# A change to a kernel

A Trainium2 kernel in Tile. Each change is traced through the code before it is run; then its result is given, and at the end why.

## The inputs

From the reference program:

~~~python
D_MODEL = 1024
BATCH = 1
SEQ = 256
DEPTH = 2
HEAD_DIM = 64
A_HEADS = 8
A_KV_HEADS = 2
A_GROUP = A_HEADS // A_KV_HEADS
A_WINDOW = 128
A_BLOCK = 128
A_BAND_BLOCKS = 3
B_HEADS = 8
GRID_W = 64
B_MAX_ROWS = 8
B_WIN_C = 16
B_QBLOCK_C = 16
B_KBAND_C = 32
FFN_HIDDEN = -(-8 * D_MODEL // (3 * 256)) * 256
ROPE_THETA = 10000.0
EPS = 1e-6
NEG = -1e30
A_Q_W = A_HEADS * HEAD_DIM
A_KV_W = A_KV_HEADS * HEAD_DIM
B_W = B_HEADS * HEAD_DIM
IN_WIDTHS = [A_Q_W, A_KV_W, A_KV_W, B_W, B_W, B_W, D_MODEL, D_MODEL]
IN_COLS = sum(IN_WIDTHS)
IN_SPLITS = np.cumsum(IN_WIDTHS)[:-1].tolist()
N_HEADS_A = 8
HEAD_DIM_A = 64
D_A = N_HEADS_A * HEAD_DIM_A
ATTN_PATTERNS = ((128, 1), (512, 4), (2048, 16))
ATTN_BLOCK = 128
NUM_BUCKETS = 32
MAX_DISTANCE = 2048
N_HEADS_M = 4
HEAD_DIM_M = 128
D_M = N_HEADS_M * HEAD_DIM_M
CONV_K = 4
MLSTM_CHUNK = 128
P_IN = 3 * D_A + 2 * D_M
D_FF = 2816
N_EXPERTS = 8
TOP_K = 2
D_FF_E = 3584
N_DENSE = (DEPTH + 1) // 2
N_MOE = DEPTH // 2
def setup_inputs(seed=0):
    out = dict(first_inputs(seed))
    for name, value in second_inputs(seed + 1).items():
        if name != "x":
            out[name + "_2"] = value
    return out
def setup_inputs(seed=0):
    import zlib
    import numpy as np
    out = dict(_drawn_inputs(seed))
    spreads = {}
    factors = {'attn_norm_g': 7.415,
     'q_norm_a': 8.0,
     'k_norm_a': 8.0,
     'sink_a': 8.0,
     'q_norm_b': 8.0,
     'k_norm_b': 8.0,
     'rel_bias_b': 2.836,
     'rel_bias_2': 3.507,
     'b_gate_2': 8.0,
     'conv_b_2': 8.0,
     'm_norm_g_2': 25.453,
     'router_b_2': 8.0}
    for name, (base, spread) in spreads.items():
        noise = np.random.default_rng([zlib.crc32(name.encode()), seed]).standard_normal(out[name].shape)
        drawn = base * np.exp(spread * noise) if base else spread * noise
        out[name] = __import__('jax').numpy.asarray(drawn.astype(out[name].dtype))
    for name, factor in factors.items():
        out[name] = (out[name] * factor).astype(out[name].dtype)
    return out
~~~

## The kernel

This version passes the check below. Parts that the changes do not touch are left out, as marked.

~~~python
import contextlib
import math
import numpy as np
import concourse.bass as bass
import concourse.tile as tile
from concourse import mybir
F32 = mybir.dt.float32
F32R = mybir.dt.float32r
I32 = mybir.dt.int32
BF16 = mybir.dt.bfloat16
AF = mybir.ActivationFunctionType
ALU = mybir.AluOpType
AX = mybir.AxisListType
S, D, NL, FF, FE, NE = 256, 1024, 2, 2816, 3584, 8
NEG = -1e30
ALPHA = (2.0 * NL) ** 0.25
TWO_PI = 2.0 * math.pi
MAGIC = 12582912.0
_BUFS = {
    "raw": 4, "wh": 5, "wl": 5, "s2": 24, "bc": 2, "tiny": 40, "mm": 4, "ax": 4,
    "taps": 2, "bif": 2, "stats": 2, "rms": 4,
}
_AHEAD = 3
_START = 1
_SEG = [6, 4, 4]
_RANK = [0, 4, 1, 5, 2, 6, 3, 7]
_SMALL = 64
_ROOMS = [_SMALL if r > 3 else 128 for r in _RANK]
_QUADS = 2
_LEAD = 4
_BESIDE = 1
_APART = 4
_WAIT = {"m15": 4, "m16": 2, "x0": 4, "t": 13, "r": 31, "g": 3, "g0": 7, "h": 3, "h2": 2, "y": 3, "p": 2, "a0": 4, "a1": 0, "a2": 2, "q": 9, "k": 6, "b": 11, "s0": 0, "s1": 2, "s2": 5, "s3": 4, "s2x": 4, "s3x": 3, "o": 2, "mix": 3, "u": 5, "x": 3, "n0": 4, "n1": 1, "m0": 4, "m1": 1, "m2": 1, "m3": 0, "m4": 0, "m5": 2, "m6": 3, "m7": 3, "m8": 1, "m9": 4, "m10": 0, "m11": 3, "m12": 0, "m13": 7, "m14": 5}
_THEN = ["0", "1", "2", "3"] + ["raw"] * _BUFS["raw"] + ["xT"]
_CYCLES = [["0", "1", "2", "3", "s2a", "s2b", "s2c"] + _THEN[4:], _THEN]
# ... lines 36 to 42 left out
_WIDE = 8192
_COLS = {}
def _constants():
# ... lines 46 to 48 left out
    early["inv"] = np.tile((10000.0 ** (-np.arange(32, dtype=np.float64) / 32))[None, :], (128, 1))
# ... lines 50 to 58 left out
    cols["iota"] = np.tile(p[None, :] + 1.0, (128, 1))
    cols["fold"] = (p[:, None] % 8 == np.arange(8)[None, :]).astype(float)
    cols["rev8"] = np.tile((8.0 - np.arange(8))[None, :], (128, 1))
    cols["iota2"] = np.tile(p[None, :] % _SMALL + 1.0, (128, 1))
    cols["index8"] = np.tile(np.arange(8.0)[None, :], (128, 1))
    cols["tie8"] = np.tile(np.where(np.arange(8) == 0, 1000.0, -np.arange(8) / 16.0)[None, :], (128, 1))
    cols["rank8"] = np.tile(np.array(_RANK, float)[None, :], (128, 1))
    got = []
    for group, where in ((cols, False), (early, True)):
        at = 0
# ... lines 69 to 73 left out
_CST, _EARLY = _constants()
def _multiplicity():
    p = np.arange(128)[:, None]
    dist = np.concatenate([p - np.arange(128)[None, :], p + 128 - np.arange(256)[None, :]], axis=1)
    c = (
        ((dist >= 0) & (dist <= 128)).astype(int)
        + ((dist >= 0) & (dist <= 512) & (dist % 4 == 0))
        + ((dist >= 0) & (dist <= 2048) & (dist % 16 == 0))
    )
    return np.where(c > 0, np.log(np.maximum(c, 1)), NEG).astype(np.float32)
class _Nothing:
    shape = (128, 1)
    def __getattr__(self, name):
        return self
    def __call__(self, *a, **k):
        return self
    def __getitem__(self, i):
        return self
    def __enter__(self):
        return self
    def __exit__(self, *a):
        return None
    def __gt__(self, o):
        return self
class Weights:
    def __init__(self):
        self.pieces, self.parts = [], []
        self.size = {}
    def add(self, blocks, w, e, raw):
        name = "wpre" if e is None else "wexp"
        per, sub = 2048 // w, 1024 // w
        for i in range(0, len(blocks), per):
            part = blocks[i : i + per]
            n = len(part)
            key = (name, e)
            at = self.size.get(key, 0)
            self.size[key] = at + 128 * n * w
            for j in range(0, n, sub):
                self.parts.append((len(self.pieces), j, min(sub, n - j), raw))
            self.pieces.append((name, e, at, n, w, part))
class Stream:
# ... lines 115 to 118 left out
        self.done, self.held, self.lead, self.free = -1, True, _AHEAD, set()
        self.slots, last, used = [], {}, {}
# ... lines 121 to 134 left out
    def room(self, a, n, w):
        k = self.k
        if a == "raw":
            return [k.tl(k.ring, "raw", [128, n, w])], n
        if a[:2] == "s2":
            return [k.s2(1, 512) for _ in range(n)], 1
        if a == "xT":
            raw = k.tl(k.keep, "xTl", [128, 8, S], F32R).bitcast(F32)
            return [raw.rearrange("p a b -> p (a b)")[:, : n * w].rearrange("p (n w) -> p n w", w=w)], n
        at = 2048 * int(a)
        return [k.wide[:, at : at + n * w].rearrange("p (n w) -> p n w", w=w)], n
    def load(self, upto):
        k = self.k
        while self.loaded < len(self.order.pieces) and (self.loaded < upto if upto else self.slots[self.loaded][1] <= self.done):
# ... lines 149 to 159 left out
            for i, raw in enumerate(tiles):
                step = per if 0 < self.loaded < len(self.order.pieces) - 1 else 1024 // w
                for j in range(0, per, step):
                    k.nc.sync.dma_start(raw[:, j : j + step], src[:, per * i + j : per * i + j + step])
                    if k.between is not None:
                        k.between()
# ... lines 166 to 168 left out
    def ahead(self, upto):
# ... lines 170 to 172 left out
        while self.split < min(upto, len(parts)):
# ... lines 174 to 183 left out
            for i in range(0, m, step):
                h, l = wh[:, i : i + step], wl[:, i : i + step]
                raw = tiles[(j + i) // per][:, (j + i) % per : (j + i) % per + step]
                nc.scalar.copy(h, raw)
                nc.vector.tensor_tensor(l, raw, h.bitcast(F32), op=ALU.subtract)
            self.ready[self.split] = [(wh[:, i], wl[:, i]) for i in range(m)]
            self.split += 1
            if self.split == len(parts) or parts[self.split][0] != p:
                self.gone(p)
    def gone(self, p):
        del self.raw[p]
        self.free.add(p)
        while self.done + 1 in self.free:
            self.done += 1
        self.load(0)
    def next(self):
        self.used += 1
        self.ahead(max(self.used, min(self.used + self.lead, self.over + _BUFS["wh"])))
        return self.ready.pop(self.used - 1)
    def release(self):
        p, _, _, plain = self.order.parts[self.over]
        self.over += 1
        if plain and (self.over == len(self.order.parts) or self.order.parts[self.over][0] != p):
            self.gone(p)
        self.ahead(min(self.used + self.lead, self.over + _BUFS["wh"]))
class Transposed:
    def __init__(self, k, make):
        self.k, self.make = k, make
        self.tiles = None
        self.gens, self.r, self.rh = {}, [None, None], [None, None]
    def parts(self):
        if self.tiles is None:
            k = self.k
            self.tiles = [k.tl(k.keep, tag, [128, 8, S], F32R) for tag in ("xTh", "xTl")]
        return self.tiles
    def feed(self, t, n):
        self.gens[t, n] = None
        self.gens[t, n] = self.k.go(self.make(t, n, self))
    def cut(self, t, n, src):
        hi, lo = (a[:, 4 * n : 4 * n + 4, 128 * t : 128 * t + 128] for a in self.parts())
        self.k.split_T(lambda i: src[:, 128 * i : 128 * i + 128], 4, hi, lo)
    def all(self):
        self.k.finish(*self.gens.values())
    def __call__(self, t, k):
        self.k.finish(self.gens[t, k // 4])
        hi, lo = self.parts()
        return hi[:, k, 128 * t : 128 * t + 128], lo[:, k, 128 * t : 128 * t + 128]
class Kernel:
    def __init__(self, tc, io, upto="all", orders=None):
        self.tc, self.nc, self.io = tc, tc.nc, io
# ... lines 234 to 245 left out
    def tl(self, pool, tag, shape, dt=F32):
        self.uid += 1
        if self.dry:
            return _Nothing()
        return pool.tile(list(shape), dt, tag=tag, name=f"{tag}_{self.uid}", bufs=_BUFS.get(tag, 1))
    def s2(self, *shape, dt=F32):
        return self.tl(self.work, "s2", [128, *shape], dt)
    def row(self, *shape):
        return self.tl(self.work, "bc", [128, *shape])
    def tiny(self, *shape):
        return self.tl(self.small, "tiny", [128, *shape])
    def ax(self, *shape):
        return self.tl(self.psum, "ax", [128, *shape])
    def mm(self, *shape):
        return self.tl(self.psum, "mm", [128, *shape])
    def c(self, name):
        a, b, early = _COLS[name]
        return self.early[:, a:b] if early else self.cst[:, a:b]
    def w(self, name, i=0):
        at, n = _ROOM[name]
        return self.wide[:, at + n * i : at + n * i + n]
    def bcast_row(self, dst, src, queue=None):
        (queue or self.nc.gpsimd).dma_start(dst, src.partition_broadcast(128))
    def go(self, gen):
        self.side.append(gen)
        self.step(gen)
        return gen
    def step(self, gen):
        try:
            next(gen)
        except StopIteration:
            self.side.remove(gen)
    def tick(self):
        self.ticks += 1
        for g in list(self.side):
            if g in self.side:
                self.step(g)
    def wait(self, name):
        for _ in range(_WAIT[name]):
            yield
    def until(self, *gens):
        while any(g in self.side for g in gens):
            yield
    def finish(self, *gens):
        for g in gens:
            while g in self.side:
                self.tick()
    def begin(self, blocks, w=512, e=None, raw=False):
        if self.dry:
            self.order.add(blocks, w, e, raw)
    def parts(self, n, w=512):
        sub = 1024 // w
        for j in range(0, n, sub):
            m = min(sub, n - j)
            yield j, ([(_Nothing(), _Nothing())] * m if self.dry else self.stream.next())
    def used(self):
        if not self.dry:
            self.stream.release()
    def mac(self, out, x, w, first, last):
        nc = self.nc
        (xh, xl), (wh, wl) = x, w
        nc.tensor.matmul(out, xh, wh, start=first, stop=False)
        nc.tensor.matmul(out, xh, wl, start=False, stop=False)
        nc.tensor.matmul(out, xl, wh, start=False, stop=last)
# ... lines 310 to 313 left out
        def part(t, j, blocks):
            if out[t] is None:
                out[t] = self.mm(w)
            for i, b in enumerate(blocks):
                k = j + i
                self.mac(out[t], lhs(t, k), b, k == 0, k == nk - 1)
            if j + len(blocks) == nk:
                done(t, out[t])
            self.tick()
# ... lines 323 to 325 left out
        for _ in range(inner):
# ... lines 327 to 358 left out
    def evac(self, dst, src):
        nc = self.nc
        self.ev += 1
        if self.ev % 2:
            nc.scalar.copy(dst, src)
        else:
            nc.vector.tensor_copy(dst, src)
    def rstd(self, ss, shape, scale, eps):
        nc = self.nc
        r = self.tiny(*shape)
        mh = self.mhalf
        nc.vector.tensor_scalar(r, ss, scale, eps, op0=ALU.mult, op1=ALU.add)
        nc.gpsimd.tensor_tensor(r, r, mh.to_broadcast([128, *shape]), op=ALU.pow)
        return r
    def split_T(self, src, n, hi, lo, scale=None):
        nc = self.nc
        ps = self.ax(n, 128)
        for i in range(n):
            nc.tensor.transpose(ps[:, i], src(i), self.c("ident"))
        if scale is None:
            nc.scalar.copy(hi, ps)
            nc.vector.tensor_tensor(lo, ps, hi.bitcast(F32), op=ALU.subtract)
        else:
            nc.scalar.activation(hi, ps, AF.Copy, scale=scale)
            nc.vector.scalar_tensor_tensor(lo, ps, scale, hi.bitcast(F32), op0=ALU.mult, op1=ALU.subtract)
    def to_T(self, src, n, *dst):
        nc = self.nc
        ps = self.ax(n, 128)
        for i in range(n):
            nc.tensor.transpose(ps[:, i], src(i), self.c("ident"))
        m = n // len(dst)
        for i, d in enumerate(dst):
            self.evac(d, ps[:, m * i : m * i + m, 0 : d.shape[-1]])
    def plain(self, t, n, xT):
        z = slice(512 * n, 512 * n + 512)
        yield from self.wait("p")
        xT.cut(t, n, self.x[t][:, z])
# ... lines 396 to 415 left out
    def normed(self, g, b, routed=False):
        st = [self.tiny(2, 6) for _ in range(2)]
        def f(t, n, xT):
            nc = self.nc
            V = nc.vector
            x = self.x[t]
            V.bn_stats(st[t][:, n], x[:, 512 * n : 512 * n + 512])
            if n == 0:
                yield from self.until_set(xT.gens, (t, 1))
                yield from self.until(xT.gens[t, 1])
                return
            mv = self.tiny(2)
            V.bn_aggr(mv, st[t])
            r = self.rstd(mv[:, 1:2], (1,), 1.0, 1e-5)
            Z = [slice(512 * i, 512 * i + 512) for i in range(2)]
            for z in Z:
                V.scalar_tensor_tensor(x[:, z], x[:, z], mv[:, 0:1], g[:, z], op0=ALU.subtract, op1=ALU.mult)
            for z in Z:
                V.scalar_tensor_tensor(x[:, z], x[:, z], r, b[:, z], op0=ALU.mult, op1=ALU.add)
# ... lines 435 to 442 left out
    def until_set(self, d, key):
        while key not in d:
            yield
    def rope_tables(self):
        nc = self.nc
        pos = self.tiny(2)
        V = nc.gpsimd
        V.tensor_copy(pos, self.pos)
        ang, n, nh, nl, t0 = [self.s2(2, 32) for _ in range(5)]
        def less(a, v):
            V.tensor_scalar(t0, a, v, None, op0=ALU.mult)
            V.tensor_tensor(ang, ang, t0, op=ALU.subtract)
        for t in range(2):
            V.tensor_scalar(ang[:, t], self.c("inv"), pos[:, t : t + 1], None, op0=ALU.mult)
        V.tensor_scalar(n, ang, 1.0 / TWO_PI, MAGIC, op0=ALU.mult, op1=ALU.add)
        V.tensor_scalar(n, n, MAGIC, None, op0=ALU.subtract)
        V.tensor_scalar(nh, n, 1.0 / 4096, MAGIC, op0=ALU.mult, op1=ALU.add)
        V.tensor_scalar(nh, nh, MAGIC, 4096.0, op0=ALU.subtract, op1=ALU.mult)
        V.tensor_tensor(nl, n, nh, op=ALU.subtract)
        rest, parts = TWO_PI, []
        for _ in range(4):
# ... lines 464 to 471 left out
        V.tensor_scalar(n, ang, 1.0 / TWO_PI, MAGIC, op0=ALU.mult, op1=ALU.add)
        V.tensor_scalar(n, n, MAGIC, None, op0=ALU.subtract)
        for v in parts:
            less(n, v)
# ... lines 476 to 487 left out
    def rope_gains(self, g, scale, i):
        V = self.nc.vector
        gc, gs = (self.w("gain", 2 * i + j).rearrange("p (t c) -> p t c", t=2) for j in range(2))
        for half in range(2):
            a = slice(32 * half, 32 * half + 32)
            b = slice(32 - 32 * half, 64 - 32 * half)
            ga = g[:, None, a].to_broadcast([128, 2, 32])
            gb = g[:, None, b].to_broadcast([128, 2, 32])
            V.scalar_tensor_tensor(gc[:, :, a], self.cos, scale, ga, op0=ALU.mult, op1=ALU.mult)
            V.scalar_tensor_tensor(gs[:, :, a], self.sin if half else self.nsin, scale, gb, op0=ALU.mult, op1=ALU.mult)
        return gc, gs
    def head_norm(self, ps, nh, scale):
        nc = self.nc
        v = ps.rearrange("p (h d) -> p h d", d=64)
        q = self.s2(nh, 64)
        ss = self.tiny(nh)
        nc.scalar.activation(q, v, AF.Square, scale=scale)
        nc.vector.reduce_sum(ss, q, axis=AX.X)
        r = self.rstd(ss, (nh,), 1.0 / 64, 1e-6)
        for _ in range(5):
            yield
        nc.vector.scalar_tensor_tensor(q, v, scale, r[:, :, None].to_broadcast([128, nh, 64]), op0=ALU.mult, op1=ALU.mult)
        return q
    def rope(self, qn, nh, gains, t, out):
        V = self.nc.vector
        gc, gs = gains
        sw = self.s2(nh, 64)
        V.tensor_tensor(
            sw.rearrange("p h (two d) -> p h two d", two=2),
            qn.rearrange("p h (two d) -> p h two d", two=2)[:, :, ::-1, :],
            gs[:, t].rearrange("p (two d) -> p two d", two=2)[:, None].to_broadcast([128, nh, 2, 32]),
            op=ALU.mult,
        )
        V.tensor_tensor(qn, qn, gc[:, t, None].to_broadcast([128, nh, 64]), op=ALU.mult)
        V.tensor_tensor(out, qn, sw, op=ALU.add)
    def scores(self, t, h0, q, k, nk):
        ps = [self.ax(2, nk) for _ in range(2)]
        for i in range(2):
            for a in range(2):
                h = h0 + 2 * i + a
                self.nc.tensor.matmul(ps[a][:, i], q(t, h), k(h, nk), start=True, stop=True)
        return ps
    def softmax_quad(self, t, h0, q, k, v, bias, nk, sink, hi, lo, beside):
        nc = self.nc
        V = nc.vector
        nt = nk // 128
        ps = self.scores(t, h0, q, k, nk)
        P = [self.s2(2, nk) for _ in range(2)]
# ... lines 536 to 546 left out
        if sink is not None:
            es = self.tiny(2, 2)
            V.tensor_tensor(es, sink[:, h0 : h0 + 4].rearrange("p (i a) -> p a i", a=2), mx, op=ALU.subtract)
        yield from self.wait("s1")
        for a in range(2):
# ... lines 552 to 560 left out
        PT = []
# ... lines 562 to 577 left out
        nc.scalar.copy(hi[:, z], po)
        V.tensor_tensor(lo[:, z], po, hi[:, z].bitcast(F32), op=ALU.subtract)
    def attention(self, name, deps, q, k, v, bias, nk, sink, y, beside=None, turn=None):
        yield from self.until(*deps())
# ... lines 582 to 585 left out
        live = []
# ... lines 587 to 619 left out
            def hidden(j, t, ps):
                u = self.s2(2, 256)
                if xT.r[t] is None:
                    nc.scalar.activation(u[:, 0], ps[:, 0:256], AF.Silu)
                    nc.vector.tensor_tensor(u[:, 1], ps[:, 256:512], u[:, 0], op=ALU.mult)
                else:
                    nc.scalar.activation(u[:, 0], ps[:, 0:256], AF.Silu, scale=xT.r[t])
                    nc.vector.scalar_tensor_tensor(u[:, 1], ps[:, 256:512], xT.r[t], u[:, 0], op0=ALU.mult, op1=ALU.mult)
                yield from self.wait("u")
                d = self.s2(4, 128, dt=F32R)
                self.split_T(lambda i: u[:, 1, 128 * i : 128 * i + 128], 2, d[:, 0:2], d[:, 2:4])
                uT[j, t] = d
            gens = {}
            def start(j):
                return lambda t, ps: gens.__setitem__((j, t), self.go(hidden(j, t, ps)))
# ... lines 635 to 637 left out
            def lhs(t, k):
                j = done + k // 2
                self.finish(gens[j, t])
                d = uT[j, t]
                return d[:, k % 2], d[:, 2 + k % 2]
            last = done + seg == nj
            for n in range(2):
                def add(t, ps):
                    xs = x[t][:, 512 * n : 512 * n + 512]
                    if done == 0 and first != 1.0:
                        nc.vector.scalar_tensor_tensor(xs, xs, first, ps, op0=ALU.mult, op1=ALU.add)
                    else:
                        nc.vector.tensor_tensor(xs, xs, ps, op=ALU.add)
                    if last:
                        nxt.feed(t, n)
                self.project(lhs, 2 * seg, [(da, di, 512 * n, 512)], add, k0=2 * done, outer=4 if last and n else 0)
            done += seg
    def branches(self, G, which, l):
        V = self.nc.vector
        for br, (wait, y, arr, side) in enumerate(which):
            def lhs(t, k):
                self.finish(wait)
                return y[t][0][:, k], y[t][1][:, k]
            for n in range(2):
                def gated(t, ps):
                    self.finish(*self.late)
                    z = D * side + 512 * n
                    g = G[t][:, z : z + 512]
                    V.scalar_tensor_tensor(g, g, 1.0, ps, op0=ALU.add, op1=ALU.mult)
                    if br:
                        V.tensor_tensor(G[t][:, 512 * n : 512 * n + 512], G[t][:, 512 * n : 512 * n + 512], G[t][:, D + 512 * n : D + 512 * n + 512], op=ALU.add)
                        self.mixed[t, n] = self.go(self.mix(G, t, n))
                self.project(lhs, 4, [(arr, (l,), 512 * n, 512)], gated, outer=2 if br else 0)
    def mix(self, G, t, n):
        yield from self.wait("mix")
        hi, lo = self.s2(4, 128, dt=F32R), self.s2(4, 128, dt=F32R)
        self.split_T(lambda i: G[t][:, 512 * n + 128 * i : 512 * n + 128 * i + 128], 4, hi, lo, scale=0.5)
        self.mixed_T[t, n] = hi, lo
    def mixed_lhs(self, t, k):
        self.finish(self.mixed[t, k // 4])
        hi, lo = self.mixed_T[t, k // 4]
        return hi[:, k % 4], lo[:, k % 4]
    def heads_g(self, l):
        hg = self.w("heads", l)
        self.bcast_row(hg, self.io["heads_g"][l], self.nc.sync)
        return hg
    def first_block(self, l, xT, nxt, heads):
        nc = self.nc
        V = nc.vector
        io = self.io
# ... lines 688 to 695 left out
        G = [self.tl(self.keep, f"gate{t}", [128, 2 * D]) for t in range(2)]
        W = lambda c0, n: [("w_in", (l,), c0, n)]
# ... lines 698 to 701 left out
        def head_gains():
            for _ in range(4):
                yield
            yield from self.until(self.tables)
            gains["q"] = self.rope_gains(hg[:, 0:64], 0.125, 0)
            yield
            gains["k"] = self.rope_gains(hg[:, 64:128], 1.0, 1)
            V.tensor_scalar(gqb, hg[:, 128:192], 0.125, None, op0=ALU.mult)
        ready = self.go(head_gains())
        def prep_q(t, ps):
            qn = yield from self.head_norm(ps, 8, xT.r[t])
            yield from self.until(ready)
            yield
            self.rope(qn, 8, gains["q"], t, qn)
            yield from self.wait("q")
            d = self.s2(4, 128)
            f = qn.rearrange("p h d -> p (h d)")
            self.to_T(lambda i: f[:, 128 * i : 128 * i + 128], 4, d)
            qT[t] = d
        def prep_k(t, ps):
            nc.scalar.activation(va[:, t], ps[:, 128:256], AF.Copy, scale=xT.r[t])
            kn = yield from self.head_norm(ps[:, 0:128], 2, xT.r[t])
            yield
            kd = self.s2(2, 2, 64)
            self.rope(kn, 2, gains["k"], t, kd[:, :, 0])
            V.tensor_copy(kd[:, :, 1], kd[:, :, 0])
            yield from self.wait("k")
            f = kd.rearrange("p h two d -> p h (two d)")
            self.to_T(lambda i: f[:, i], 2, kT[:, :, 128 * t : 128 * t + 128])
        later = lambda f: lambda t, ps: prep.append(self.go(f(t, ps)))
        def keep_v(t, ps):
            vb[t] = self.s2(512)
            nc.scalar.activation(vb[t], ps, AF.Copy, scale=xT.r[t])
# ... lines 735 to 744 left out
        A = self.go(self.attention(
# ... lines 746 to 752 left out
        def prep_b(put, gain):
            def f(t, ps):
                qn = yield from self.head_norm(ps, 8, xT.r[t])
                V.tensor_tensor(qn, qn, gain[:, None].to_broadcast([128, 8, 64]), op=ALU.mult)
                yield from self.wait("b")
                r = qn.rearrange("p h d -> p (h d)")
                self.to_T(lambda i: r[:, 128 * i : 128 * i + 128], 4, *put(t))
            return f
        def put_q(t):
            qT2[t] = self.s2(4, 128)
            return [qT2[t]]
        def put_k(t):
            for i in range(2):
                if i not in kT2:
                    kT2[i] = self.s2(2, S)
            return [kT2[i][:, :, 128 * t : 128 * t + 128] for i in range(2)]
# ... lines 769 to 772 left out
        B = self.go(self.attention(
# ... lines 774 to 780 left out
            def tanh(t, ps):
                nc.scalar.activation(G[t][:, 512 * j : 512 * j + 512], ps, AF.Tanh, scale=xT.rh[t])
# ... lines 783 to 789 left out
            def add(t, ps):
                xs = x[t][:, 512 * n : 512 * n + 512]
                V.tensor_tensor(xs, xs, ps, op=ALU.add)
                xT.feed(t, n)
            self.project(self.mixed_lhs, 8, [("w_out", (l,), 512 * n, 512)], add, outer=4 if n else 0)
        self.ffn(xT, (("w_gate", (l,), 0), ("w_up", (l,), 0)), ("w_down", (l,)), 1.0, nxt)
    def log_sigmoid(self, f, shape):
        nc = self.nc
        V = nc.vector
        e, z, q, p = [self.tiny(*shape) for _ in range(4)]
        V.tensor_scalar(e, f, -1.0, None, op0=ALU.mult)
        V.tensor_tensor(e, e, f, op=ALU.min)
        nc.scalar.activation(e, e, AF.Exp)
        yield
        V.tensor_scalar(z, e, 2.0, None, op0=ALU.add)
        V.reciprocal(z, z)
        V.tensor_tensor(z, z, e, op=ALU.mult)
        V.tensor_tensor(q, z, z, op=ALU.mult)
# ... lines 808 to 813 left out
        V.tensor_tensor(p, p, z, op=ALU.mult)
        V.tensor_scalar(e, f, 0.0, None, op0=ALU.min)
        V.tensor_tensor(e, e, p, op=ALU.subtract)
        yield
        return e
    def conv(self, ps, taps, h, xx, wait):
        nc = self.nc
        V = nc.vector
# ... lines 822 to 829 left out
        V.scalar_tensor_tensor(a, th, 1.0, a, op0=ALU.add, op1=ALU.mult)
        xx[h] = d
    def mlstm(self, l, deps, xx, thz, mg, bif, wif, out):
        nc = self.nc
        V, T = nc.vector, nc.tensor
# ... lines 835 to 896 left out
        V.tensor_copy(b, ps)
        V.tensor_tensor(r, gi, b[:, 0:2], op=ALU.subtract)
        nc.gpsimd.memset(mp[:, 0], 0.0)
        yield from self.wait("m5")
        C, ends = None, []
        for t in range(2):
            z = slice(128 * t, 128 * t + 128)
            mx = self.tiny(4)
            A, W = self.s2(4, 128), self.s2(4, 128)
# ... lines 906 to 918 left out
            for h in range(4):
                T.transpose(ps[:, h], mx[:, h : h + 1].to_broadcast([128, 128]), self.c("ident"))
            V.tensor_tensor(A, self.c("cmaskT")[:, None].to_broadcast([128, 4, 128]), ps, op=ALU.subtract)
            if t == 0:
                V.tensor_tensor(mp[:, 1], b[:, 2], ps[:, :, 127], op=ALU.add)
# ... lines 924 to 928 left out
            if t:
                iw = self.tiny(4)
                V.tensor_tensor(iw, mp[:, 1], mx, op=ALU.subtract)
                nc.scalar.activation(iw, iw, AF.Exp)
            yield from self.wait("m8")
# ... lines 934 to 942 left out
            if t == 0:
                V.tensor_tensor(kt, kt, A[:, :, 127:128].to_broadcast([128, 4, 128]), op=ALU.mult)
                yield from self.wait("m11")
                C = vv[:, 3]
# ... lines 947 to 961 left out
    def mlstm_out(self, t, num, em, thz, mg, out):
        nc = self.nc
        V = nc.vector
# ... lines 965 to 967 left out
        V.tensor_tensor(den, den, em, op=ALU.max)
        V.reciprocal(den, den)
        y = self.s2(4, 128)
        mv, st = self.tiny(4, 2), self.tl(self.small, "stats", [128, 4, 6])
        V.tensor_tensor(y, num[:, :, 0:128], den[:, :, None].to_broadcast([128, 4, 128]), op=ALU.mult)
        for h in range(4):
            V.bn_stats(st[:, h], y[:, h])
            V.bn_aggr(mv[:, h], st[:, h])
        rs = self.rstd(mv[:, :, 1], (4,), 1.0, 1e-5)
        yield from self.wait("m13")
        for h in range(4):
            V.tensor_scalar(y[:, h], y[:, h], mv[:, h, 0:1], rs[:, h : h + 1], op0=ALU.subtract, op1=ALU.mult)
        f = y.rearrange("p h d -> p (h d)")
        V.tensor_tensor(f, f, mg, op=ALU.mult)
        V.scalar_tensor_tensor(f, thz, 1.0, f, op0=ALU.add, op1=ALU.mult)
# ... lines 983 to 986 left out
    def ln_rows(self, l, i):
        g, b = self.row(D), self.row(D)
        self.bcast_row(g, self.io["ln_g"][l, i])
        self.bcast_row(b, self.io["ln_b"][l, i])
        return g, b
    def second_block(self, l, xT):
        nc, io = self.nc, self.io
        V = nc.vector
# ... lines 995 to 1006 left out
            lc = self.s2(384)
            nc.gpsimd.dma_start(lc, io["lc"])
            nc.gpsimd.tensor_tensor(self.bias2, self.bias2, lc[:, None].to_broadcast([128, 8, 384]), op=ALU.add)
        bias = self.bias2
        G = [self.tl(self.keep, f"gate{t}", [128, 2 * D]) for t in range(2)]
        xx, thz, convs, gates = {}, {}, [], []
        def conv(c, ps):
            for i in range(2):
                convs.append(self.go(self.conv(ps[:, i], taps[:, c + i], c + i, xx, None)))
        def tanh_z(t, ps):
            thz[t] = self.s2(512)
            nc.scalar.activation(thz[t], ps, AF.Tanh, scale=0.5)
        def keep_v(t, ps):
            va[t] = self.s2(512)
            self.evac(va[t], ps)
        qT, kT, va = {}, {}, {}
        self.project(xT, 8, [("w_in_2", (l,), 1024, 512)], keep_v, outer=4)
        self.project_T(xT, "w_in_2", l, 1536, conv)
        ym, ya = {}, {}
        M = self.go(self.mlstm(l, convs, xx, thz, mg, bif, wif, ym))
        def keep(dst, scale):
            def f(c, ps):
                d = self.s2(2, S)
                nc.scalar.activation(d, ps, AF.Copy, scale=scale)
                dst[c // 2] = d
            return f
        self.project_T(xT, "w_in_2", l, 0, keep(qT, 0.125))
        self.project_T(xT, "w_in_2", l, 512, keep(kT, 1.0))
        half = lambda h: slice(64 * (h % 2), 64 * (h % 2) + 64)
        pair = lambda h: (h // 4, h // 2 % 2)
        A = self.go(self.attention(
            "a2", lambda: [],
            lambda t, h: qT[h // 4][half(h), h // 2 % 2, 128 * t : 128 * t + 128],
            lambda h, nk: kT[h // 4][half(h), h // 2 % 2, 0:nk],
            lambda h, kt: va[kt][:, 64 * h : 64 * h + 64],
            lambda t, h: bias[:, h, 128 * t : 128 + 256 * t], lambda t: 128 * (t + 1), None, ya, M,
        ))
        self.project(xT, 8, [("w_in_2", (l,), 2048, 512)], tanh_z)
        for n in range(2):
            bg = self.row(D)
            self.bcast_row(bg, io["b_gate"][l, n])
            for j in range(2):
                def gate(t, ps, g, b):
                    V.tensor_tensor(g, ps, b, op=ALU.add)
                    yield
                    nc.scalar.activation(g, g, AF.Tanh, scale=0.5)
                at = D * n + 512 * j
                self.project(
                    xT, 8, [("w_gate_2", (l,), at, 512)],
                    lambda t, ps: gates.append(self.go(gate(t, ps, G[t][:, at : at + 512], bg[:, 512 * j : 512 * j + 512]))),
                )
        if l % 2:
            self.load_router()
        self.mixed, self.mixed_T = {}, {}
        self.late = gates
        self.branches(G, ((A, ya, "w_br_a_2", 0), (M, ym, "w_br_m_2", 1)), l)
        g, b = self.ln_rows(l, 0)
        xT = Transposed(self, self.normed(g, b, l % 2 == 1))
        for n in range(2):
            def add(t, ps):
                xs = x[t][:, 512 * n : 512 * n + 512]
                V.scalar_tensor_tensor(xs, xs, ALPHA, ps, op0=ALU.mult, op1=ALU.add)
                xT.feed(t, n)
            self.project(self.mixed_lhs, 8, [("w_o_2", (l,), 512 * n, 512)], add, outer=4 if n else 0)
        if l % 2 == 0:
            g, b = self.ln_rows(l, 1)
            nxt = Transposed(self, self.normed(g, b))
            self.ffn(xT, (("ffn_w13_2", (l // 2,), 0), ("ffn_w13_2", (l // 2,), FF)), ("ffn_w2_2", (l // 2,)), ALPHA, nxt)
            return nxt
        if self.upto == "pre":
            xT.all()
            for t in range(2):
                nc.sync.dma_start(io["out"][128 * t : 128 * t + 128], x[t])
            return
        self.moe(xT, l)
    def last_norm(self, st, g, b):
        nc = self.nc
        V = nc.vector
        mv, r = [], []
        for t in range(2):
            mv.append(self.tiny(2))
            V.bn_aggr(mv[t], st[t])
            r.append(self.rstd(mv[t][:, 1:2], (1,), 1.0, 1e-5))
        Z = [slice(512 * n, 512 * n + 512) for n in range(2)]
        for t in range(2):
            x = self.x[t]
            for z in Z:
                V.scalar_tensor_tensor(x[:, z], x[:, z], mv[t][:, 0:1], g[:, z], op0=ALU.subtract, op1=ALU.mult)
            for z in Z:
                V.scalar_tensor_tensor(x[:, z], x[:, z], r[t], b[:, z], op0=ALU.mult, op1=ALU.add)
                nc.sync.dma_start(self.io["out"][128 * t : 128 * t + 128, z], x[:, z])
    def load_router(self):
        nc, io = self.nc, self.io
        V = nc.vector
        rw = self.s2(8, 8)
        nc.gpsimd.dma_start(rw, io["router_w"])
        rs = self.tl(self.small, "r_w", [128, 8, 16], F32R)
        nc.scalar.copy(rs[:, :, 0:8], rw)
        V.tensor_tensor(rs[:, :, 8:16], rw, rs[:, :, 0:8].bitcast(F32), op=ALU.subtract)
        rb = self.tl(self.small, "r_b", [16, 1])
        nc.gpsimd.dma_start(rb, io["router_b"])
        self.router = rs, rb
        self.counts = self.tl(self.small, "r_c", [128, 256], BF16)
        nc.gpsimd.tensor_copy(self.counts[:, 0:128], self.c("supper"))
        nc.gpsimd.tensor_copy(self.counts[:, 128:256], self.c("ones"))
    def routed(self, xT):
        nc = self.nc
        T = nc.tensor
        rs, rb = self.router
        ps = self.ax(2, 128)[0:16]
        for i, a in enumerate(xT.parts()):
            for k in range(8):
                T.matmul(ps.rearrange("p t c -> p (t c)"), rs[:, k], a[:, k], start=i == k == 0, stop=i == 1 and k == 7)
        both = self.s2(2, 128)[0:16]
        nc.vector.tensor_scalar(both, ps, rb, None, op0=ALU.add)
        self.logits = self.ax(2, 8)
        for t in range(2):
            T.matmul(self.logits[:, t], both[:, t], self.c("fold")[0:16], start=t == 0, stop=True, skip_group_check=True)
    def split_x(self, t):
        nc = self.nc
        if t == 0:
            self.xh = self.tl(self.keep, "gate0", [128, 2, D], F32R)
            self.xl = self.tl(self.keep, "gate1", [128, 2, D], F32R)
        nc.scalar.copy(self.xh[:, t], self.x[t])
        nc.vector.tensor_tensor(self.xl[:, t], self.x[t], self.xh[:, t].bitcast(F32), op=ALU.subtract)
    def route(self):
        nc = self.nc
        V, T = nc.vector, nc.tensor
        bc = [128, 2, 8]
        rev = self.c("rev8")[:, None].to_broadcast(bc)
        def top(L):
            v, at, oh = self.tiny(2), self.tiny(2), self.tiny(2, 8)
            V.reduce_max(v, L, axis=AX.X)
            V.tensor_tensor(oh, L, v[:, :, None].to_broadcast(bc), op=ALU.is_equal)
            V.tensor_tensor(oh, oh, rev, op=ALU.mult)
            V.reduce_max(at, oh, axis=AX.X)
            V.tensor_tensor(oh, oh, at[:, :, None].to_broadcast(bc), op=ALU.is_equal)
            return v, oh
        keep = lambda n, dt=F32: self.tl(self.small, n, [128, 2, 8], dt)
        gate, sel, key = keep("r_gate"), keep("r_sel", BF16), keep("r_key")
        L = self.tiny(2, 8)
        v1, o1 = top(self.logits)
        V.scalar_tensor_tensor(L, o1, -3e38, self.logits, op0=ALU.mult, op1=ALU.add)
        v2, o2 = top(L)
        V.tensor_tensor(sel, o1, o2, op=ALU.add)
        ps = self.ax(3, 8)
        before, ones = self.counts[:, 0:128], self.counts[:, 128:256]
        T.matmul(ps[:, 0], before, sel[:, 0], start=True, stop=True)
        T.matmul(ps[:, 1], ones, sel[:, 0], start=True, stop=False)
        T.matmul(ps[:, 1], before, sel[:, 1], start=False, stop=True)
        V.scalar_tensor_tensor(key, ps[:, 0:2], 1.0, sel, op0=ALU.add, op1=ALU.mult)
        self.gate, self.key = gate, key
        self.most = self.tl(self.small, "r_most", [128, 1], I32)
        self.which = self.tl(self.small, "r_which", [128, 8], I32)
        self.rooms = self.tl(self.small, "r_rooms", [128, 8])
        self.gates, self.keys = keep("r_gates"), keep("r_keys")
        def rest():
            for _ in range(14):
                yield
            e, w = self.tiny(2), self.tiny(2)
            V.tensor_tensor(e, v2, v1, op=ALU.subtract)
            nc.scalar.activation(e, e, AF.Exp)
            V.tensor_scalar(w, e, 1.0, None, op0=ALU.add)
            V.reciprocal(w, w)
            V.tensor_tensor(e, e, w, op=ALU.mult)
            V.tensor_tensor(o1, o1, w[:, :, None].to_broadcast(bc), op=ALU.mult)
# ... lines 1173 to 1184 left out
            V.tensor_scalar(self.rooms, self.rooms, 128.0, None, op0=ALU.add)
            V.tensor_tensor(over, ps, self.rooms, op=ALU.subtract)
            V.reduce_max(most, over, axis=AX.X)
            V.tensor_scalar(most, most, 256.0, None, op0=ALU.add)
# ... lines 1189 to 1207 left out
    def place(self, i):
        if i not in self.places:
            self.places[i] = self.nc.values_load(
                self.which[0:1, i : i + 1], engines=(mybir.EngineType.SP,), min_val=0, max_val=NE - 1
            )
        return self.places[i]
    def gather(self, key, got, room=128):
        nc = self.nc
        V, T = nc.vector, nc.tensor
# ... lines 1217 to 1219 left out
        yield from self.wait("g0")
        rows = []
        for n in range(2):
            ps = self.ax(512)
            z = slice(512 * n, 512 * n + 512)
            i = 0
            for t in range(2):
                for src in (self.xh, self.xl):
                    T.matmul(ps, oh[:, t], src[:, t, z], start=i == 0, stop=i == 3)
                    i += 1
            rows.append(self.s2(512))
            self.evac(rows[n], ps)
            yield
        if room == 128:
# ... lines 1234 to 1238 left out
        for n in range(2):
            yield from self.wait("g")
            z = slice(4 * n, 4 * n + 4)
            src = lambda i: rows[n][:, 128 * i : 128 * i + 128]
            if room == 128:
                self.split_T(src, 4, both[:, 0, z], both[:, 1, z])
# ... lines 1245 to 1251 left out
    def expert(self, e, got, gate, added, room=128, final=False):
        nc = self.nc
        V, T = nc.vector, nc.tensor
# ... lines 1255 to 1258 left out
        many = room == 128
# ... lines 1260 to 1280 left out
        def hidden(j, ps):
            u = self.s2(2, 256)
            nc.scalar.activation(u[:, 0], ps[:, 0:256], AF.Silu)
            V.tensor_tensor(u[:, 1], ps[:, 256:512], u[:, 0], op=ALU.mult)
            yield from self.wait("h")
            d = self.s2(2, 2, 128, dt=F32R)
            self.split_T(lambda i: u[:, 1, 128 * i : 128 * i + 128], 2, d[:, 0], d[:, 1])
            hT[j] = d
        def scatter(ps, rows):
            yh, yl = self.s2(512, dt=F32R), self.s2(512, dt=F32R)
            nc.scalar.copy(yh, ps)
            V.tensor_tensor(yl, ps, yh.bitcast(F32), op=ALU.subtract)
            yield from self.wait("y")
            for t in range(2):
                for n, z in rows:
                    ps = self.ax(512)
                    kw = {} if many else dict(tile_position=(z.start, 0))
# ... lines 1298 to 1353 left out
                        gens[j] = self.go((hidden if many else hidden_few)(j, ps))
                    self.tick()
                    self.used()
            if many:
                self.free = end
            if final and end:
                total["gen"] = self.go(weighted())
            if y is None:
                y = [self.mm(512) for _ in range(2)] if many else self.ax(512)
            self.begin([(128 * k, [("exp_w2_2", (0,), 512 * n, 512)]) for k in range(2 * done, 2 * (done + seg)) for n in range(2)], e=e, raw=not many)
            for k0, blocks in self.parts(4 * seg):
                for i, b in enumerate(blocks):
                    k, n = 2 * done + (k0 + i) // 2, (k0 + i) % 2
                    self.finish(gens[k // 2 if many else k // 2 | 1])
                    h = hT[k // 2]
                    if many:
                        self.mac(y[n], (h[:, 0, k % 2], h[:, 1, k % 2]), b, k == 0, k == nk - 1)
                    else:
                        z = 64 * n
                        T.matmul(y[z : z + 64], h[:, k % 2], b, start=k == 0, stop=k == nk - 1, tile_position=(0, z))
                if k == nk - 1 and n:
                    if final:
                        gens["y"] = [self.go(scatter_last(y))]
                    elif many:
                        gens["y"] = [self.go(scatter(y[i], [(i, slice(0, 128))])) for i in range(2)]
                    else:
                        gens["y"] = [self.go(scatter(y, [(i, slice(64 * i, 64 * i + 64)) for i in range(2)]))]
                self.tick()
                self.used()
            done += seg
            yield gens.get("y")
    def moe(self, xT, l):
        nc, tc = self.nc, self.tc
        V = nc.vector
        xT.all()
        rest = self.route()
        rows = self.ln_rows(l, 1)
        col = lambda a, e: a[:, :, e : e + 1]
        got = {}
        def gather(*which):
            for e in which:
                if e:
                    yield from self.until(rest)
                yield from self.gather(col(self.keys if e else self.key, e), got[e][1], _ROOMS[e])
        def gathers(*which):
            which = [e for e in which if e < NE]
            gen = gather(*which)
            for e in which:
                got[e] = gen, []
            self.go(gen)
        self.free = True
        gathers(0)
        self.go(rest)
        gathers(1)
        if not self.dry:
            self.stream.held, self.stream.lead = False, _BUFS["wh"]
            self.stream.load(0)
            self.stream.ahead(self.stream.used + self.stream.lead)
            self.stream.lead = _LEAD
        st = [self.tl(self.small, f"r_st{t}", [128, 2, 6]) for t in range(2)]
        last = []
        for e in range(0, NE, 2):
            end = e + 2 == NE
            added = lambda t, n, x: V.bn_stats(st[t][:, n], x)
            first = self.expert(e, got[e], col(self.gates if e else self.gate, e), None, _ROOMS[e])
            second = self.expert(e + 1, got[e + 1], col(self.gates, e + 1), added, _ROOMS[e + 1], end)
            for i in range(len(_SEG)):
                last = next(first)
                if i + 1 == len(_SEG):
                    gathers(e + 2, e + 3)
                    if end:
                        over = nc.values_load(self.most[0:1, 0:1], min_val=0, max_val=2 * S)
                next(second)
            self.finish(*last)
        self.finish(*self.side)
        with tc.If(over > 256):
            V.tensor_tensor(self.key, self.key, self.rooms[:, None, :].to_broadcast([128, 2, 8]), op=ALU.subtract)
            with tc.For_i(0, NE) as e, self.again(e):
                got = []
                self.free = True
                gen = self.go(self.gather(col(self.key, 0), got))
                for last in self.expert(-1, (gen, got), col(self.gate, 0), None):
                    pass
                self.finish(*last)
                for a in (self.key, self.gate):
                    spare = self.tiny(2, 8)
                    V.tensor_copy(spare, a)
                    V.tensor_copy(a[:, :, 0:7], spare[:, :, 1:8])
            for t in range(2):
                for n in range(2):
                    V.bn_stats(st[t][:, n], self.x[t][:, 512 * n : 512 * n + 512])
        self.last_norm(st, *rows)
    @contextlib.contextmanager
    def again(self, e):
        before = self.order, self.stream
        self.order = self.orders[1]
        self.stream = None if self.dry else Stream(self, self.order, e)
        yield
        self.order, self.stream = before
    def run(self):
        nc, tc, io = self.nc, self.tc, self.io
        with tc.tile_pool(name="keep", bufs=1) as self.keep, tc.tile_pool(name="ring", bufs=1) as self.ring, \
             tc.tile_pool(name="work", bufs=1) as self.work, tc.tile_pool(name="small", bufs=1) as self.small, \
             tc.tile_pool(name="psum", bufs=4, space=bass.MemoryType.PSUM) as self.psum, tc.manual_schedule():
            self.pos = self.tl(self.small, "posi", [128, 2], I32)
            nc.gpsimd.dma_start(self.pos, io["pos"])
            self.wide = self.tl(self.work, "wide", [128, _WIDE])
            self.early = self.w("early")
            self.x = [self.tl(self.keep, f"x{t}", [128, D]) for t in range(2)]
            self.cst = self.tl(self.keep, "cst", [128, _CST.shape[1]])
            g = self.row(D)
            x = io["x"]
            z = [slice(512 * n, 512 * n + 512) for n in range(2)]
            nc.sync.dma_start(self.x[0][:, z[0]], x[0:128, z[0]])
            nc.sync.dma_start(self.cst[:, 0:128], io["cst"][:, 0:128])
            self.between = lambda: self.bcast_row(g[:, z[0]], io["attn_g"][0, z[0]], nc.sync)
            if not self.dry:
                self.stream.load(1)
            nc.sync.dma_start(self.x[0][:, z[1]], x[0:128, z[1]])
            self.bcast_row(g[:, z[1]], io["attn_g"][0, z[1]], nc.sync)
            nc.sync.dma_start(self.x[1], x[128:256])
            if not self.dry:
                self.stream.load(3)
            nc.sync.dma_start(self.early, io["early"])
            nc.sync.dma_start(self.cst[:, 128:], io["cst"][:, 128:])
            heads = [self.heads_g(l) for l in range(NL)]
            self.mhalf = self.tl(self.small, "mhalf", [128, 1])
            nc.gpsimd.memset(self.mhalf, -0.5)
            xT = Transposed(self, self.scaled(g, "x0"))
            xT.feed(0, 0)
            xT.all()
            if not self.dry:
                self.stream.ahead(1)
            xT.feed(0, 1)
            if not self.dry:
                self.stream.lead = _START
                self.stream.ahead(2)
            for n in range(2):
                xT.feed(1, n)
            self.tables = self.go(self.rope_tables())
            for l in range(NL):
                if l + 1 < NL:
                    g = self.row(D)
                    self.bcast_row(g, io["attn_g"][l + 1])
                    nxt = Transposed(self, self.scaled(g))
                else:
                    nxt = Transposed(self, self.plain)
                self.first_block(l, xT, nxt, heads[l])
                xT = nxt
                if self.upto == f"a{l}":
                    xT.all()
                    for t in range(2):
                        nc.sync.dma_start(io["out"][128 * t : 128 * t + 128], self.x[t])
                    return
            for l in range(NL):
                xT = self.second_block(l, xT)
            self.finish(*self.side)
def _bias_b(rb):
    p = np.arange(128)
    rl, qc = p // 64, p % 64
    j = np.arange(6)[None, :, None]
    kc = np.arange(64)[None, None, :]
    dr = j + 5 - rl[:, None, None]
    dc = kc - qc[:, None, None] + 15
    cs = np.clip(qc - 8, 0, 48)[:, None, None]
    valid = (kc >= cs) & (kc < cs + 16) & (j >= 0)
    n = rb.shape[2] * rb.shape[3]
    at = np.where(valid, dr * rb.shape[3] + np.clip(dc, 0, 30), n)
# ... lines 1522 to 1524 left out
def _bias_d(rb):
    p = np.arange(128)[:, None]
    dist = np.concatenate([p - np.arange(128)[None, :], p + 128 - np.arange(256)[None, :]], axis=1)
    d = np.maximum(dist, 0)
    far = np.log(np.maximum(d, 16).astype(np.float32) / np.float32(16)) / np.float32(math.log(128)) * np.float32(16)
    bucket = np.where(d < 16, d, np.minimum(16 + far.astype(np.int32), 31))
    return rb[bucket].transpose(0, 2, 1)
# ... lines 1532 to 1553 left out
_PRE = ("w_in", "w_proj_a", "w_proj_b", "w_out", "w_gate", "w_up", "w_down",
        "w_in_2", "w_gate_2", "w_br_a_2", "w_br_m_2", "w_o_2", "ffn_w13_2", "ffn_w2_2")
def _pack(out, order, inp, name, e):
    for n, at_e, at, nb, w, part in order.pieces:
        if (n, at_e) != (name, e):
            continue
        rows = []
        for k0, cols in part:
            rows.append(np.concatenate([inp[r[0]][r[1]][k0 : k0 + 128, r[2] : r[2] + r[3]] for r in cols], axis=1))
        block = np.concatenate(rows, axis=1)
        out[at : at + block.size] = block.reshape(-1)
def build(inp, upto="all"):
    import concourse.bacc as bacc
    nc = bacc.Bacc("TRN2", target_bir_lowering=False, num_devices=1)
    arrays = _small(inp)
    io = {k: nc.dram_tensor(f"in_{k}", v.shape, mybir.dt.from_np(v.dtype), kind="ExternalInput").ap() for k, v in arrays.items()}
    sizes = {"wpre": (sum(int(np.prod(inp[k].shape)) for k in _PRE),), "wexp": (NE, 3 * D * FE)}
    for k, shape in sizes.items():
        io[k] = nc.dram_tensor(f"in_{k}", shape, F32, kind="ExternalInput").ap()
    io["out"] = nc.dram_tensor("out_0_dram", (S, D), F32, kind="ExternalOutput").ap()
    dry = Kernel(_Nothing(), {k: _Nothing() for k in io}, upto)
    dry.run()
    with tile.TileContext(nc) as tc:
        Kernel(tc, io, upto, dry.orders).run()
    arrays["wpre"] = np.zeros(sizes["wpre"], np.float32)
    arrays["wexp"] = np.zeros(sizes["wexp"], np.float32)
    _pack(arrays["wpre"], dry.orders[0], inp, "wpre", None)
    for e in range(NE):
        _pack(arrays["wexp"][e], dry.orders[0], {n: inp[n][:, e] for n in ("exp_w13_2", "exp_w2_2")}, "wexp", 0)
    return nc, {f"in_{k}": v for k, v in arrays.items()}
def kernel(**inputs):
    from concourse.bass_utils import run_bass_kernel_spmd
    nc, arrays = build({k: np.asarray(v) for k, v in inputs.items()})
    r = run_bass_kernel_spmd(nc, [arrays], core_ids=[0])
    return r.results[0]["out_0_dram"].reshape(1, S, D)
~~~

## The check

Each version is built for the chip and then run in the instruction-level simulator with its race detector on. The run must end, and the outputs must be finite and agree with the reference within bounds. A version can fail by a data race, a semaphore race, a deadlock, NaN or inf, wrong values, a read of memory that it has not written, or a refusal by the build. The simulator fills memory that was never written with NaN and refuses most reads of bytes that still belong to an earlier tile. Tile gives a tile its slot at its first write; tiles of one tag take their slots in the order in which the code first writes them, while other ready work may be reordered; a deadlock over slots is found when the kernel is built.

## Change 1, to the kernel above

~~~diff
--- before.py
+++ after.py
@@ -1079,7 +1079,7 @@
                 nc.sync.dma_start(io["out"][128 * t : 128 * t + 128], x[t])
             return
         self.moe(xT, l)
-    def last_norm(self, st, g, b):
+    def last_norm(self, st, g, b, out):
         nc = self.nc
         V = nc.vector
         mv, r = [], []
@@ -1090,11 +1090,11 @@
         Z = [slice(512 * n, 512 * n + 512) for n in range(2)]
         for t in range(2):
             x = self.x[t]
-            for z in Z:
-                V.scalar_tensor_tensor(x[:, z], x[:, z], mv[t][:, 0:1], g[:, z], op0=ALU.subtract, op1=ALU.mult)
-            for z in Z:
-                V.scalar_tensor_tensor(x[:, z], x[:, z], r[t], b[:, z], op0=ALU.mult, op1=ALU.add)
-                nc.sync.dma_start(self.io["out"][128 * t : 128 * t + 128, z], x[:, z])
+            for z, y in zip(Z, out[t]):
+                V.scalar_tensor_tensor(y, x[:, z], mv[t][:, 0:1], g[:, z], op0=ALU.subtract, op1=ALU.mult)
+            for z, y in zip(Z, out[t]):
+                V.scalar_tensor_tensor(y, y, r[t], b[:, z], op0=ALU.mult, op1=ALU.add)
+                nc.sync.dma_start(self.io["out"][128 * t : 128 * t + 128, z], y)
     def load_router(self):
         nc, io = self.nc, self.io
         V = nc.vector
@@ -1426,6 +1426,8 @@
                 next(second)
             self.finish(*last)
         self.finish(*self.side)
+        out = [[self.s2(512) for _ in range(2)] for _ in range(2)]
+        self.last_norm(st, *rows, out)
         with tc.If(over > 256):
             V.tensor_tensor(self.key, self.key, self.rooms[:, None, :].to_broadcast([128, 2, 8]), op=ALU.subtract)
             with tc.For_i(0, NE) as e, self.again(e):
@@ -1442,7 +1444,7 @@
             for t in range(2):
                 for n in range(2):
                     V.bn_stats(st[t][:, n], self.x[t][:, 512 * n : 512 * n + 512])
-        self.last_norm(st, *rows)
+            self.last_norm(st, *rows, out)
     @contextlib.contextmanager
     def again(self, e):
         before = self.order, self.stream
~~~

### Trace

1. The diff, hunk by hunk.
 - `last_norm(self, st, g, b, out)`: the signature gains a list of destinations.
 - Body: subtract-and-gain writes `y` from `x[:, z]`. The second pass reads and writes `y`, and the output DMA reads `y`. `self.x` (keep pool, tags `x0`, `x1`) is only read.
 - `moe`, before the `If`: four `s2` tiles [128, 512] are made (tag `s2`, 24 slots), and `last_norm` runs on them.
 - `moe`, inside the `If` and after the `For_i`: `last_norm(st, *rows, out)` runs again. The unconditional call after the `If` goes away.

2. Shapes and operands. `Z` is [0:512], [512:1024], and `out[t]` has two tiles, so `zip(Z, out[t])` gives two pairs for each t. `y` is [128, 512], as are `x[:, z]`, `g[:, z]` and `b[:, z]`. `mv[t][:, 0:1]` and `r[t]` are [128, 1] fp32. Every operand is SBUF fp32 starting at partition 0, legal on the Vector engine. The first op has separate input and output, and the second has `y` as both at the same positions, as the old code did with `x`. The DMA destination `io["out"][128*t : 128*t+128, z]` is [128, 512], matching `y`.

3. The dry run. `self.s2` gives `_Nothing` there, but `out` is a real list of real lists, so `out[t]` and the zip work. `rows` is a real tuple of two, which `*rows` unpacks. `last_norm` calls no `begin` or `parts`, so the order of pieces recorded for `_pack` is unaffected. Stub and real run stay in step.

4. Branch not taken (`over` <= 256). Are `st` and `x` complete at the new call? `added` calls `V.bn_stats(st[t][:, n], x)` and is handed to the odd experts. Where `scatter_last` calls it is left out. In the old code, with the branch not taken, nothing wrote `x` or `st` between `self.finish(*self.side)` and `last_norm`. The new call stands right after that finish, so it sees the same values. For t=0, z=0: y = (x - mean)·g, then y·r + b, the same arithmetic. All four [128, 512] blocks of `out` are sent, so nothing of the output is missed.

5. Branch taken. Does the loop start from an already normalised `x`? The old routine overwrote `x[:, z]`. The new one writes only `y`, so the added call leaves the sum intact for the overflow loop. After the loop, `V.bn_stats(st[t][:, n], ...)` recomputes all four statistics from the new `x`. The second `last_norm` then takes fresh `mv` and `r` tiles and rewrites all four `y` from `x`. The final contents are the right ones. An indentation that kept it inside `For_i` would merely have used stale statistics, but it sits at the level of `for t in range(2)`, after the loop.

6. Who keeps `g` and `b` alive? `rows = self.ln_rows(l, 1)` takes both `bc` slots. The last read used to be after the `If` and is now inside its tail. Nothing in the printed loop or in `last_norm` calls `self.row`, so a third `bc` request is not seen. Both remain held across the loop as before.

7. Two writes of the same DRAM bytes. The first call sends `out[0:128, 0:512]` from `y00`, and the second call sends the same range from `y00` again, both on the SP queue. Queue order would not help: the Trainium skill says of DMA that a later transfer on the same queue and engine is not ordered with the earlier one's write, and that the completion semaphore is what orders them. Is there one? In the second call, `V.scalar_tensor_tensor(y, x[:, z], ...)` overwrites the SBUF bytes that DMA 1 reads. Tile records that write-after-read dependency on the tile, so the Vector write waits for DMA 1's completion. DMA 2 reads `y` and so waits on the Vector engine. The chain is DMA 1 complete, then V, then DMA 2, for each of the four tiles separately, since each block keeps the same `y` in both calls. The DRAM write pair is ordered even without any tracking of DRAM itself.

8. Other hazards on shared tiles. The early call reads `x` on the Vector engine, and the loop's expert updates `x` later. That is write-after-read, tracked by tile. `bn_aggr(mv[t], st[t])` reads `st`, and the later `bn_stats` rewrites it on the same engine, tracked too. `self.rstd` uses GpSimd `pow` on a `tiny` tile with `self.mhalf`, both SBUF, with Tile's waits both ways. No PSUM is involved.

9. Slots of `tiny`: the first call takes `mv` and the `rstd` tile for two t, 4 slots of 40. All end with that call. The second takes 4 more. By then the overflow loop's `spare` and gather tiles are past their last use. Before it, `st` lives under its own tags `r_st0`, `r_st1`, so it does not use them up.

10. Slots of `s2`: this is the new pressure. The four `out` tiles are first written before the `If` and last used inside it, so they hold 4 of 24 throughout the loop, leaving 20. What does the loop demand? `expert(-1, ...)` runs alone with room 128. From the printed part: gather takes `rows`, 2 slots, until split. `hidden` takes `u` and `d` per j, with `d` kept as `hT[j]` for the segment. The longest segment is `_SEG[0]` = 6, so 6 `d` plus a few `u` (wait `"h"` is 3 ticks). `scatter` takes `yh` and `yl` for two n, 4 slots, after the last segment of 4 (4 `d`). These come to roughly 6 + 3 = 9 in the middle and 8 at the end.

11. The stream can also take `s2`: `room` for `s2a`, `s2b`, `s2c` makes n tiles each, 4 at w=512, hence 12 slots. Which of `_CYCLES` the loop's Stream uses is in left-out lines. Suppose the larger list. Those are pieces 4 to 6 of the order. One j of w13 is 8 blocks of 512 columns, that is 2 pieces, so they serve j=2 and j=3 and go with `gone` after splitting. At the start the load is 12 + 4 (`out`) + 2 (`rows`) = 18, plus any mask in left-out gather lines. At j=2 it is at most 12 + 4 + two `d` + about two `u` = 20. By j=5 the 12 have gone: 4 + 6 + 3 = 13. All are under 24 by this estimate, though some takers are unseen.

12. Correction to the scope of step 11: the slots also have to be free when the first `y` is written. `self.finish(*self.side)` has issued all experts' work by then and every older `s2` tile of the experts has its last reader earlier in the code, so waiting for a slot cannot point forward. The value of `over` comes from `values_load` well before, unaffected.

13. Reads of bytes never written: each `y` has its full 512 columns written by the first pass before the second pass or DMA. In the second call it is rewritten in full before being read. If the branch is skipped, nothing reads `out` afterwards. That closes on the `for z, y in zip(Z, out[t])` writes.

14. Weighing. No certain fault on any path was found. The riskiest new access is the second DMA into the same output rows, closed by the rewrite of the same `y` that must wait for the first DMA. The remaining risk is a slot deadlock in `s2`, with four tiles held across the loop; the countable load stays below 24. The forecast is a pass.

Verdict before the run: it passes the check (chance of passing: 83 in 100).

### Result

The version deadlocked.

~~~text
DeadlockException: Deadlock detected!
Tile s2_3705_17628 (needed by I-17616, BassTileLoopBlock from kernel.py::1433) is waiting for a slot of tag 's2' of pool 'work' (bufs=24); only 4 of that tag's slots are held (by s2_3697_17588, s2_3698_17589, s2_3699_17590, s2_3700_17591), but this control-flow block can't start until as many are free as its body uses.
If the tiles on a line above must be live at the same time, raise bufs= for their tag or give some of them another tag.
  line 1588, in kernel: nc, arrays = build({k: np.asarray(v) for k, v in inputs.items()})
  line 1578, in build: with tile.TileContext(nc) as tc:
~~~

## Trying a fix

The message reports a slot wait for tag `s2`: of 24 slots only the four of `s2_3697_17588` to `s2_3700_17591` are held, yet the loop block at line 1433, the `with tc.For_i(0, NE)` line, cannot start. Those four are `out`, first written before the `If` and used again by `self.last_norm(st, *rows, out)` after the loop. So 20 slots are free, and the body must need more than 20. The trace counted tiles live together; the block reserves slots before it starts. The added call inside the `If` set it off. A repair can end the four tiles before the `If`. After the loop `self.x` may be overwritten, as in the old code. Losing the shared `y` also loses the order that it gave the two DMAs to one output block, so a replacement must supply it.

~~~diff
--- before.py
+++ after.py
@@ -1429,4 +1429,6 @@
         out = [[self.s2(512) for _ in range(2)] for _ in range(2)]
         self.last_norm(st, *rows, out)
+        for y in out[0] + out[1]:
+            V.tensor_copy(y[:, 0:1], self.mhalf)
         with tc.If(over > 256):
             V.tensor_tensor(self.key, self.key, self.rooms[:, None, :].to_broadcast([128, 2, 8]), op=ALU.subtract)
@@ -1445,5 +1447,5 @@
                 for n in range(2):
                     V.bn_stats(st[t][:, n], self.x[t][:, 512 * n : 512 * n + 512])
-            self.last_norm(st, *rows, out)
+            self.last_norm(st, *rows, [[x[:, 512 * n : 512 * n + 512] for n in range(2)] for x in self.x])
     @contextlib.contextmanager
     def again(self, e):
~~~

The four `s2` tiles now end before the `If`, so the loop can have all 24 slots, as in the passing kernel. Each one-column copy overwrites bytes that a first output DMA reads, so Vector waits for that DMA. The second normalisation follows on Vector, and its DMAs wait for it. No new space is taken, and `rows` stay held as before. Some risk remains in `tiny` or `bc` tiles used inside the `If`; a pass is likely. Chance of passing: 86 in 100.

The patched version passed the check.

The run confirms that ending the four tiles before the `If` cures the deadlock and keeps the early norm; the patched version was not run on a chip. "a replacement must supply it" is too strong: a loop charged all 24 slots, which is likely, already waits for those DMAs. In that case the copies add no order that the second DMAs need. They give that order whatever the loop is charged, and Vector waits for the first DMAs even when the loop is skipped.

## Why change 1 failed

The deciding rule comes from the message: a control-flow block cannot start until as many slots of a tag are free as its body uses. With the order fixed by `tc.manual_schedule()`, as here, such a wait can never be met by tiles that the block does not use and whose last reader stands behind the block. Before the change, `last_norm` normalised `self.x` in place, so it held no `s2` tile across the loop. That is still sound after the loop, since nothing reads the sum afterwards.

On a chip. The build stops while the instructions are being ordered, so no program exists and nothing reaches a chip.

The trace in hindsight. Steps 10 and 11 reached the right place and applied the wrong rule. They rely on estimates of tiles live at one moment, 8 to 20, assuming without a check that a loop block takes slots one by one, like straight code.

The printed code already had the warning: tiles written before `with tc.For_i` and used after it, plus a body that makes 28 `u` and `d` tiles in turn (`_SEG` sums to 14), 2 `rows` and 4 in `scatter`, at least 34 from the printed lines against 20 slots left.

Step 12, "waiting for a slot cannot point forward", holds for the slots that the first `y` tiles wait for. It never asked what waits for the slots that `y` then holds, or which later instruction releases them: the loop's wait does point forward. Step 14 repeated the live-count margin as the closing reason.

Step 7's ordering argument through a rewritten `y` describes only the failing version. In the patched version the second DMA reads `self.x`, and that argument does not carry over; there the order can rest on the one-column copies, and likely also on the loop's own wait for the slots.

To carry over. When a change keeps pool tiles in use across a `tc.If` or `tc.For_i` whose body does not use them, subtract them from the tag's `bufs` and ask whether the rest covers all the slots of that tag that the block's body uses, since the block waits for them together. A hand estimate of the live peak does not settle that, and a body that writes more tiles of the tag than `bufs` may be charged every slot. If their last use stands after the block and, as under `tc.manual_schedule()` here, cannot be reordered ahead of it, too few free slots is a deadlock.
